# A change to a kernel

A Trainium2 kernel in Tile. Each change is traced through the code before it is run; then its result is given, and at the end why.

## The inputs

From the reference program:

~~~python
D_MODEL = 2048
BATCH = 1
SEQ = 512
DEPTH = 1
D_MIX = D_MODEL
GLA_HEADS = 4
GLA_DK = 64
GLA_DV = 128
GLA_GATE_RANK = 16
GLA_GATE_NORMALIZER = 16.0
HGRN_HEADS = 4
HGRN_DK = 128
HGRN_DV = 128
MLA_HEADS = 8
MLA_Q_RANK = 512
MLA_KV_RANK = 512
MLA_NOPE = 128
MLA_ROPE = 64
MLA_DV = 128
ROPE_THETA = 10000.0
D_FF = -(-8 * D_MODEL // (3 * 256)) * 256
CHUNK = 64
Q_BLOCK = 128
EPS = 1e-6
IN_SIZES = (
    GLA_HEADS * GLA_DK,
    GLA_HEADS * GLA_DK,
    GLA_HEADS * GLA_DV,
    GLA_GATE_RANK,
    GLA_HEADS * GLA_DV,
    HGRN_HEADS * HGRN_DK,
    HGRN_HEADS * HGRN_DK,
    HGRN_HEADS * HGRN_DV,
    HGRN_HEADS * HGRN_DV,
    MLA_Q_RANK,
    MLA_KV_RANK,
    MLA_ROPE,
)
D_IN = sum(IN_SIZES)
kernel_name = "hybrid_gla_hgrn2_mla_sandwich_trunk"
_first_inputs = setup_inputs
_narrow_inputs = setup_inputs
~~~

The reference program's inputs, by name, type and shape:

~~~text
x: float32 [1, 512, 2048]
positions: int32 [1, 512]
attn_pre_norm: float32 [1, 2048]
w_in: float32 [1, 2048, 4688]
gla_gate_w2: float32 [1, 16, 256]
gla_gate_b: float32 [1, 256]
gla_out_norm: float32 [1, 128]
hgrn_lb_logits: float32 [1, 512]
hgrn_out_norm: float32 [1, 128]
mla_q_norm: float32 [1, 512]
mla_wq_b: float32 [1, 512, 1536]
mla_kv_norm: float32 [1, 512]
mla_wkv_b: float32 [1, 512, 2048]
mla_out_norm: float32 [1, 1024]
w_out: float32 [1, 2048, 2048]
attn_post_norm: float32 [1, 2048]
ffn_pre_norm: float32 [1, 2048]
w_gate: float32 [1, 2048, 5632]
w_up: float32 [1, 2048, 5632]
w_down: float32 [1, 5632, 2048]
ffn_post_norm: float32 [1, 2048]
~~~

## The kernel

This version passes the check below. Parts that the changes do not touch are left out, as marked.

~~~python
from contextlib import ExitStack
import numpy as np
import concourse.bass as bass
import concourse.tile as tile
from concourse import mybir
F32 = mybir.dt.float32
F32R = mybir.dt.float32r
I32 = mybir.dt.int32
U8 = mybir.dt.uint8
AF = mybir.ActivationFunctionType
ALU = mybir.AluOpType
PSUM = bass.MemoryType.PSUM
P = 128
S = 512
D = 2048
KT = D // P
DFF = 5632
FT = DFF // P
EPS = 1e-6
NTT = S // P
NU = 62
NMIX = 15
NEXT = 22
NR = 3
NHU = 30
NEA = 8
NPRE = 26
NUNIT = FT
NLAST = 6
NWARM = 0
LEVELS = (64, 32, 16, 8, 4, 2, 1)
O_GQ, O_GK, O_GV, O_GLOW, O_GOUT = 0, 256, 512, 1024, 1040
O_HQ, O_HF, O_HI, O_HOUT = 1552, 2064, 2576, 3088
O_QC, O_KVC, O_KPE = 3600, 4112, 4624
C_PRE, C_POST, C_FFN = 0, 16, 32
C_MQ, C_MKV, C_MO = 48, 52, 56
C_GO, C_HO, C_LB, C_GB = 64, 65, 66, 70
C_INVF, C_SGN = 72, 73
NCC = 74
TWO_PI = 2.0 * np.pi
M23 = float(1.5 * 2 ** 23)
M34 = float(1.5 * 2 ** 34)
def _bits12(v):
    m, e = np.frexp(v)
    return float(np.ldexp(np.floor(m * 4096.0), e - 12))
CW1 = _bits12(TWO_PI)
CW2 = _bits12(TWO_PI - CW1)
CW3 = float(np.float32(TWO_PI - CW1 - CW2))
class Net:
    def __init__(self, tc, t, out):
        self.tc = tc
        self.nc = tc.nc
        self.t = t
        self.out = out
        self.uid = 0
    def nm(self, s):
        self.uid += 1
        return f"{s}{self.uid}"
    def u(self, dt=F32):
        return self.U.tile([P, 512], dt, tag="u", name=self.nm("u"))
    def mx(self, dt=F32):
        return self.M.tile([P, 512], dt, tag="m", name=self.nm("m"))
    def sm(self, n=4, dt=F32):
        return self.C.tile([P, 8], dt, tag="small", name=self.nm("sm"), bufs=20)[:, :n]
    def acc(self):
        return self.PA.tile([P, 512], F32, tag="acc", name=self.nm("acc"))
    def aux(self):
        return self.PX.tile([P, 512], F32, tag="aux", name=self.nm("aux"))
    def hp(self, off=40000):
        return self.tc.high_priority(off)
    def wload(self, src, n=1024):
        st = self.R.tile([P, 1024], F32, tag="ws", name=self.nm("ws"), bufs=NR)[:, :n]
        self.nc.sync.dma_start(st, src)
        return st
    def whi(self, st, n=1024):
        h = self.R.tile([P, 1024], F32R, tag="wh", name=self.nm("wh"), bufs=NR)[:, :n]
        self.nc.scalar.activation(h, st, AF.Copy)
        return h
    def wlo(self, st, h, n=1024, pool=0):
        nc = self.nc
        lo = self.R.tile([P, 1024], F32R, tag="wl", name=self.nm("wl"), bufs=NR)[:, :n]
        d = n - pool
        nc.vector.tensor_tensor(lo[:, :d], st[:, :d], h[:, :d], op=ALU.subtract)
        if pool:
            nc.gpsimd.tensor_tensor(lo[:, d:], st[:, d:], h[:, d:], op=ALU.subtract)
        return lo
    def wsplit(self, src, n=1024):
        with self.hp():
            st = self.wload(src, n)
            h = self.whi(st, n)
            return h, self.wlo(st, h, n)
    def mm3(self, ps, ah, al, bh, bl, start, stop):
        mm = self.nc.tensor.matmul
        mm(ps, lhsT=ah, rhs=bh, start=start, stop=False)
        mm(ps, lhsT=ah, rhs=bl, start=False, stop=False)
        mm(ps, lhsT=al, rhs=bh, start=False, stop=stop)
    def split(self, src, hi=None, lo=None, alloc=None):
        alloc = alloc or self.u
        hi = alloc(F32R) if hi is None else hi
        lo = alloc(F32R) if lo is None else lo
        self.nc.scalar.activation(hi, src, AF.Copy)
        self.nc.vector.tensor_tensor(lo, src, hi, op=ALU.subtract)
        return hi, lo
    def gemm_fm(self, w, blk, xs, evac, ps=None):
        nk = len(xs)
        ps = ps or [self.acc(), self.acc()]
        for kc in range(nk // 4):
            wh, wl = self.wsplit(w[blk, kc])
            for k4 in range(4):
                k = kc * 4 + k4
                xh, xl = xs[k]
                for c in range(2):
                    sl = slice(k4 * 256 + c * P, k4 * 256 + (c + 1) * P)
                    self.mm3(ps[c], wh[:, sl], wl[:, sl], xh, xl, k == 0, k == nk - 1)
        with self.hp():
            for c in range(2):
                evac(c, ps[c])
    def gemm_tm(self, w, blk, xs, evac):
        nk = len(xs)
        ps = [self.acc() for _ in range(NTT)]
        for kc in range(nk // 2):
            wh, wl = self.wsplit(w[blk, kc])
            for k2 in range(2):
                k = kc * 2 + k2
                xh, xl = xs[k]
                ws = slice(k2 * 512, (k2 + 1) * 512)
                for tt in range(NTT):
                    ts = slice(tt * P, (tt + 1) * P)
                    self.mm3(ps[tt], xh[:, ts], xl[:, ts], wh[:, ws], wl[:, ws],
                             k == 0, k == nk - 1)
        with self.hp():
            for tt in range(NTT):
                evac(tt, ps[tt])
    def rstd(self, ss, n, cols, eng=None):
        nc = self.nc
        eng = eng or nc.vector
        v = self.sm(cols)
        nc.vector.tensor_scalar(v, ss, 1.0 / n, EPS, op0=ALU.mult, op1=ALU.add)
        ii = self.sm(cols, I32)
        nc.vector.tensor_scalar(ii, v.bitcast(I32), 1, None, op0=ALU.logical_shift_right)
        y = self.sm(cols)
        nc.vector.tensor_scalar(y.bitcast(I32), ii, -1.0, 1597463007.0,
                                op0=ALU.mult, op1=ALU.add)
        w = self.sm(cols)
        eng.tensor_scalar(v, v, -0.5, None, op0=ALU.mult)
        for _ in range(3):
            eng.tensor_tensor(w, y, y, op=ALU.mult)
            eng.tensor_tensor(w, w, v, op=ALU.mult)
            if eng is nc.vector:
                eng.scalar_tensor_tensor(y, w, 1.5, y, op0=ALU.add, op1=ALU.mult)
            else:
                eng.tensor_scalar(w, w, 1.5, None, op0=ALU.add)
                eng.tensor_tensor(y, y, w, op=ALU.mult)
        return y
    def colsum(self, sqs, ps=None):
        ps = self.aux()[:, :NTT] if ps is None else ps
        for tt in range(NTT):
            for i, sq in enumerate(sqs):
                self.nc.tensor.matmul(ps[:, tt:tt + 1], lhsT=sq[:, tt * P:(tt + 1) * P],
                                      rhs=self.one, start=i == 0, stop=i == len(sqs) - 1)
        return ps
    def bcast(self, r):
        ps = self.aux()
        for tt in range(NTT):
            self.nc.tensor.matmul(ps[:, tt * P:(tt + 1) * P],
                                  lhsT=r[:, tt:tt + 1].broadcast_to([P, P]),
                                  rhs=self.ident, start=True, stop=True)
        return ps
    def colrms(self, sqs, n):
        return self.rstd(self.colsum(sqs), n, NTT)
    def run(self, ctx):
        tc, nc, t = self.tc, self.nc, self.t
        E = ctx.enter_context
        self.C = E(tc.tile_pool(name="cst", bufs=1))
        self.R = E(tc.tile_pool(name="ring", bufs=1))
        self.U = E(tc.tile_pool(name="uni", bufs=NU))
        self.PA = E(tc.tile_pool(name="pacc", bufs=4, space=PSUM))
        self.PX = E(tc.tile_pool(name="paux", bufs=4, space=PSUM))
        nc.scalar.preload_act_table_set("natural_log_exp_and_others")
        self.consts()
        with tc.tile_pool(name="mix", bufs=NMIX) as self.M:
            c = lambda shape, dt, name: self.M.tile(shape, dt, name=name, bufs=1)
            self.rmask = c([P, 512], F32, "rmask")
            self.causal = c([P, 640], F32, "causal")
            self.w2 = c([P, 256], F32, "w2")
            self.rbx = c([P, 512], F32, "rbx")
            self.kph = c([P, 512], F32R, "kph")
            self.kpl = c([P, 512], F32R, "kpl")
            self.mixer()
        with tc.tile_pool(name="ec", bufs=1, reuse_waits="tile") as self.EC:
            self.wout()
        with tc.tile_pool(name="ext", bufs=NEXT, reuse_waits="tile") as self.M:
            self.down()
    def consts(self):
        nc, t = self.nc, self.t
        c = lambda shape, dt, name: self.C.tile(shape, dt, name=name)
        self.col = c([P, NCC], F32, "col")
        with self.hp():
            nc.sync.dma_start(self.col, t["cols"])
        self.ident = c([P, P], F32, "ident")
        nc.scalar.dma_start(self.ident, t["ident"])
        self.one = c([P, 1], F32, "one")
        nc.gpsimd.memset(self.one, 1.0)
        self.lmask = c([P, 7 * 64], U8, "lmask")
    def g(self, i):
        return self.col[:, i:i + 1]
    def load_xk(self, k):
        nc, t = self.nc, self.t
        with self.hp():
            st = self.mx()
            nc.sync.dma_start(st, t["xT"][k])
            xh, xl = self.u(F32R), self.u(F32R)
            nc.scalar.activation(xh, st, AF.Copy, scale=self.g(C_PRE + k))
            nc.vector.scalar_tensor_tensor(xl, st, self.g(C_PRE + k), xh,
                                           op0=ALU.mult, op1=ALU.subtract)
            self.x.append((xh, xl))
        if k == 0:
            self.xss = st
            nc.scalar.activation(st, st, AF.Square)
        else:
            nc.scalar.activation(st, st, AF.Square)
            (nc.vector if k % 2 else nc.gpsimd).tensor_tensor(self.xss, self.xss, st, op=ALU.add)
    def wfirst(self, src):
        nc = self.nc
        r = [self.R.tile([P, 1024], dt, tag=tag, name=self.nm(tag), bufs=NR)
             for dt, tag in ((F32, "ws"), (F32R, "wh"), (F32R, "wl"))]
        for k in range(4):
            st, h, lo = (v[:, k * 256:(k + 1) * 256] for v in r)
            with self.hp():
                nc.sync.dma_start(st, src[:, k * 256:(k + 1) * 256])
                nc.scalar.activation(h, st, AF.Copy)
                nc.vector.tensor_tensor(lo, st, h, op=ALU.subtract)
            self.load_xk(k)
        return r[1], r[2]
    def first_blocks(self, w, evac):
        nc, t = self.nc, self.t
        self.x = []
        wz = self.mx(F32R)
        nc.vector.memset(wz.bitcast(F32), 0.0)
        wp = self.aux()
        for i in range(NWARM):
            nc.tensor.matmul(wp, lhsT=wz[:, :P], rhs=wz, start=True, stop=True)
        ps = [[self.acc(), self.acc()] for _ in range(2)]
        for kc in range(KT // 4):
            for b in range(2):
                if kc == 0 and b == 0:
                    wh, wl = self.wfirst(w[b, kc])
                else:
                    wh, wl = self.wsplit(w[b, kc])
                if b == 1 and kc < 3:
                    for k in range(kc * 4 + 4, kc * 4 + 8):
                        self.load_xk(k)
                for k4 in range(4):
                    k = kc * 4 + k4
                    xh, xl = self.x[k]
                    for c in range(2):
                        sl = slice(k4 * 256 + c * P, k4 * 256 + (c + 1) * P)
                        self.mm3(ps[b][c], wh[:, sl], wl[:, sl], xh, xl, k == 0, k == KT - 1)
        self.rx = self.C.tile([P, NTT], F32, name="rx")
        with self.hp():
            nc.vector.tensor_copy(self.rx, self.colrms([self.xss], D))
            nc.scalar.copy(self.rbx, self.bcast(self.rx))
        for b in range(2):
            for c in range(2):
                evac(c, ps[b][c])
        lm = self.mx(I32)[:, :7 * 64]
        nc.sync.dma_start(lm, t["lmask"])
        nc.vector.tensor_copy(self.lmask, lm)
        nc.sync.dma_start(self.rmask, t["rmask"])
        nc.sync.dma_start(self.causal, t["causal"])
        nc.sync.dma_start(self.w2[64:80, :], t["w2"])
    def mixer(self):
        nc, t = self.nc, self.t
        wf, wt = t["wf"], t["wt"]
        def scaled(dst, fn=None, mul=None):
            def ev(c, ps):
                o = self.u()
                dst.append(o)
                if mul is None:
                    nc.vector.tensor_tensor(o, ps, self.rbx, op=ALU.mult)
                else:
                    nc.vector.scalar_tensor_tensor(o, ps, mul, self.rbx,
                                                   op0=ALU.mult, op1=ALU.mult)
                if fn is not None:
                    nc.scalar.activation(o, o, fn)
            return ev
        def tokmaj(dst, fn=AF.Copy):
            def ev(tt, ps):
                o = self.u()
                dst.append(o)
                nc.scalar.activation(o, ps, fn, scale=self.rx[:, tt:tt + 1])
            return ev
        hf, hq, hi, gk, gq, gv, qc, kvc = ([] for _ in range(8))
        self.first_blocks(wf, scaled(hf))
        for b in range(2, 4):
            self.gemm_fm(wf, b, self.x, scaled(hq, AF.Silu))
        self.gemm_tm(wt, 0, self.x, tokmaj(hi))
        self.prep_lb()
        y = [None] * 16
        done = []
        def hgrn(h):
            k, b = self.hgrn_prep(h, hf[h])
            yield
            yield from self.gla_group(hq[h], k, b, 1.0, [(hi, h, 0, P, 4 + h)], done)
        def gla(p):
            b = self.gla_prep(p, kpe)
            yield
            yield from self.gla_group(gq[p], gk[p], b, 1.0 / 16.0,
                                      [(gv, 2 * p, 0, 64, 2 * p),
                                       (gv, 2 * p + 1, 64, 128, 2 * p + 1)], done)
        def weave(*gens):
            gens = list(gens)
            while gens:
                for g in list(gens):
                    if next(g, 0) == 0:
                        gens.remove(g)
        weave(hgrn(0), hgrn(1))
        weave(hgrn(2), hgrn(3))
        kpe = self.low80()
        self.gemm_fm(wf, 4, self.x, scaled(gk))
        self.gemm_fm(wf, 5, self.x, scaled(gq, None, 0.125))
        self.gemm_tm(wt, 1, self.x, tokmaj(gv))
        self.qz = [self.u() for _ in range(4)]
        self.nqz = 0
        for z in self.qz:
            nc.gpsimd.memset(z, 0.0)
        weave(gla(0), gla(1))
        del self.qz
        for b in range(6, 8):
            self.gemm_fm(wf, b, self.x, scaled(qc))
        for b in range(8, 10):
            self.gemm_fm(wf, b, self.x, scaled(kvc))
        self.rope_tables()
        self.rope_k(kpe)
        self.lat_norm(qc, C_MQ)
        self.lat_norm(kvc, C_MKV)
        gates = {}
        for b in (3, 2):
            gates[b] = []
            self.gemm_tm(wt, b, self.x, tokmaj(gates[b], AF.Silu))
        del self.x
        kvn = [self.split(x) for x in kvc]
        qn = [self.split(x) for x in qc]
        def finish():
            for idx, o, r in done:
                sg = gates[2 + idx // 4]
                hs = slice(idx % 4 * P, (idx % 4 + 1) * P)
                for c in range(NTT):
                    cs = slice(c * P, (c + 1) * P)
                    nc.vector.scalar_tensor_tensor(o[:, cs], o[:, cs], r[:, c:c + 1],
                                                   sg[c][:, hs], op0=ALU.mult, op1=ALU.mult)
                y[idx] = o
        self.finish = finish
        self.mla(qn, kvn, y)
        self.y = y
        self.wps2 = {b: [self.aux(), self.aux()] for b in range(2)}
        for kc in range(2, 4):
            for b in range(2):
                self.wout_chunk(y, b, kc, self.wps2[b])
    def prep_lb(self):
        nc = self.nc
        lg = self.col[:, C_LB:C_LB + 4]
        c = lambda n: self.C.tile([P, 4], F32, name=n)
        e, lb, self.lba, self.lbc, self.lbn = c("lbe"), c("lbv"), c("lba"), c("lbc"), c("lbn")
        nc.vector.tensor_tensor(e, lg, lg, op=ALU.subtract)
        nc.scalar.activation(e, e, AF.Exp)
        nc.vector.reciprocal(lb, e)
        nc.vector.tensor_tensor(e, e, lb, op=ALU.mult)
        nc.vector.tensor_tensor(lb, e, e, op=ALU.subtract)
        nc.vector.tensor_scalar(self.lba, lb, 1e-18, None, op0=ALU.max)
        nc.scalar.activation(self.lba, self.lba, AF.Ln)
        nc.vector.tensor_scalar(e, lb, 0.0, -1e30, op0=ALU.is_le, op1=ALU.mult)
        nc.vector.tensor_tensor(self.lba, self.lba, e, op=ALU.add)
        nc.scalar.activation(self.lbc, lb, AF.Ln, scale=-1.0, bias=1.0)
        nc.vector.tensor_scalar(self.lbn, self.lba, -1.0, None, op0=ALU.mult)
    def softlog(self, src, bias=0.0):
        nc = self.nc
        l = self.mx()
        nc.scalar.activation(l, src, AF.Abs, bias=bias)
        nc.scalar.activation(l, l, AF.Exp, scale=-1.0)
        nc.scalar.activation(l, l, AF.Ln, bias=1.0)
        return l
    def scan(self, lg):
        b = self.mx()
        self.nc.vector.tensor_tensor_scan(b, self.rmask, lg, 0.0, op0=ALU.mult, op1=ALU.add)
        return b
    def hgrn_prep(self, h, x):
        nc = self.nc
        l = self.softlog(x)
        nc.vector.scalar_tensor_tensor(x, x, 0.0, l, op0=ALU.min, op1=ALU.subtract)
        nc.vector.tensor_scalar(x, x, self.lbc[:, h:h + 1], None, op0=ALU.add)
        l2 = self.softlog(x, self.lbn[:, h:h + 1])
        nc.vector.scalar_tensor_tensor(l, x, self.lba[:, h:h + 1], l2, op0=ALU.max, op1=ALU.add)
        b = self.scan(l)
        nc.scalar.activation(x, l, AF.Exp)
        nc.vector.tensor_scalar(x, x, -1.0, 1.0, op0=ALU.mult, op1=ALU.add)
        return x, b
    def low80(self):
        nc, t = self.nc, self.t
        ps = self.acc()
        for kc in range(2):
            wh, wl = self.wsplit(t["w80"][kc], 640)
            for k8 in range(8):
                k = kc * 8 + k8
                sl = slice(k8 * 80, (k8 + 1) * 80)
                self.mm3(ps[:80, :], wh[:, sl], wl[:, sl], *self.x[k], k == 0, k == KT - 1)
        o = self.u()
        with self.hp():
            nc.vector.tensor_tensor(o[:80], ps[:80], self.rbx[:80], op=ALU.mult)
        return o
    def gla_prep(self, p, low):
        nc = self.nc
        ps = self.aux()
        nc.tensor.matmul(ps, lhsT=self.w2[64:80, p * P:(p + 1) * P], rhs=low[64:80, :],
                         start=True, stop=True)
        z = self.mx()
        nc.scalar.activation(z, ps, AF.Identity, bias=self.g(C_GB + p))
        l = self.softlog(z)
        nc.vector.scalar_tensor_tensor(z, z, 0.0, l, op0=ALU.min, op1=ALU.subtract)
        return self.scan(z)
    def gla_group(self, q, k, b, esc, heads, done):
        nc = self.nc
        mm = nc.tensor.matmul
        nh = len(heads)
        A = []
        for (_, _, p0, p1, _) in heads:
            ps = self.aux()
            for c in range(NTT):
                cs = slice(c * P, (c + 1) * P)
                mm(ps[:, cs], lhsT=k[p0:p1, cs], rhs=q[p0:p1, cs], start=True, stop=True)
            a = self.mx()
            nc.vector.tensor_tensor(
                a.rearrange("p (c i) -> p c i", c=NTT), ps.rearrange("p (c i) -> p c i", c=NTT),
                self.ident.rearrange("p (o i) -> p o i", o=1).broadcast_to([P, NTT, P]),
                op=ALU.mult)
            A.append(a)
        pair = nh == 2
        kts = [self.mx(), self.mx()]
        for li, s in enumerate(LEVELS):
            nb = S // (2 * s)
            v3 = lambda ap: ap.rearrange("p (n t s) -> p n t s", n=nb, t=2)
            bv = v3(b)
            ref = bv[:, :, 0, s - 1:s].broadcast_to([P, nb, s])
            d = self.mx()
            dv = v3(d)
            nc.vector.tensor_tensor(dv[:, :, 1, :], bv[:, :, 1, :], ref, op=ALU.subtract)
            if s > 1:
                nc.vector.tensor_tensor(dv[:, :, 0, :], ref, bv[:, :, 0, :], op=ALU.subtract)
                nc.scalar.activation(d, d, AF.Exp, scale=esc)
                kt = kts[li % 2]
            else:
                nc.scalar.activation(dv[:, :, 1, :], dv[:, :, 1, :], AF.Exp, scale=esc)
                kt = k
            if li < 2:
                nc.gpsimd.tensor_tensor(kt, k, d, op=ALU.mult)
            elif s > 1:
                nc.gpsimd.tensor_tensor(v3(kt)[:, :, 0, :], v3(k)[:, :, 0, :], dv[:, :, 0, :],
                                        op=ALU.mult)
            m = P - s
            if pair:
                qt = self.qz[self.nqz % len(self.qz)]
                self.nqz += 1
                for h in range(2):
                    hs = slice(64 * h, 64 * h + 64)
                    c3 = lambda ap: ap[hs].rearrange("p (c n) s -> p c n s", c=NTT)
                    nc.vector.tensor_tensor(
# ... lines 467 to 474 left out
            else:
                qt = self.M.tile([P, 256], F32, tag="qt", name=self.nm("qt"), bufs=4)
# ... lines 477 to 505 left out
        for c in range(3):
            nc.tensor.transpose(ps[:, c * P:(c + 1) * P], d[:, c * P:(c + 1) * P], self.ident)
        kt = self.mx()
        nc.scalar.copy(kt[:, :n3], ps[:, :n3])
# ... lines 510 to 543 left out
    def rope_tables(self):
# ... lines 545 to 547 left out
        V = nc.vector
# ... lines 549 to 565 left out
    def rope(self, x, p1, y):
        nc = self.nc
        xs = self.mx()
        for b in range(0, p1, 64):
            nc.scalar.copy(xs[b:b + 32], x[b + 32:b + 64])
            nc.scalar.copy(xs[b + 32:b + 64], x[b:b + 32])
        nc.gpsimd.tensor_tensor(xs[:p1], xs[:p1], self.sinT[:p1], op=ALU.mult)
        nc.vector.tensor_tensor(y[:p1], x[:p1], self.cosT[:p1], op=ALU.mult)
        nc.vector.tensor_tensor(y[:p1], y[:p1], xs[:p1], op=ALU.add)
    def rope_k(self, low):
        nc = self.nc
        y = self.mx()
        self.rope(low, 64, y)
        nc.scalar.copy(y[64:128], y[0:64])
        self.split(y, self.kph, self.kpl)
# ... lines 581 to 593 left out
    def mla(self, qn, kvn, y):
# ... lines 595 to 603 left out
                def ev_v(tt, ps):
                    o = self.u()
                    nc.scalar.copy(o, ps)
                    v.append(o)
# ... lines 608 to 661 left out
        def transp(s, nk):
            pt = self.aux()
            for c in range(0, nk, P):
                nc.tensor.transpose(pt[:, c:c + P], s[:, c:c + P], self.ident)
            pT = self.mx()
            nc.scalar.copy(pT[:, :nk], pt[:, :nk])
            return pT
# ... lines 669 to 695 left out
        NUN = 8 * NTT
# ... lines 697 to 710 left out
    def wout_chunk(self, y, b, kc, ps, ts=slice(0, S)):
        wh, wl = self.wsplit(self.t["wo"][b, kc])
        for k4 in range(4):
            k = kc * 4 + k4
            yh, yl = y[k]
            for c in range(2):
                sl = slice(k4 * 256 + c * P, k4 * 256 + (c + 1) * P)
                self.mm3(ps[c][:, ts], wh[:, sl], wl[:, sl], yh[:, ts], yl[:, ts],
                         k % 8 == 0, k % 8 == 7)
    def wout_pre(self, y):
        nc = self.nc
        for i in range(8):
            ps = self.aux()
            for c in range(NTT):
                cs = slice(c * P, (c + 1) * P)
                nc.tensor.transpose(ps[:, cs], y[i][:, cs], self.ident)
            gain = self.g(C_GO if i < 4 else C_HO)
            hi, lo = self.u(F32R), self.u(F32R)
# ... lines 729 to 736 left out
    def wout(self):
# ... lines 738 to 740 left out
        with ExitStack() as ea:
            self.M = ea.enter_context(tc.tile_pool(name="ea", bufs=NEA, reuse_waits="tile"))
# ... lines 743 to 753 left out
    def ev(self):
        return self.EC.tile([P, 256], F32, tag="ev", name=self.nm("ev"), bufs=5)
    def gv(self):
        return self.EC.tile([P, 512], F32, tag="g", name=self.nm("g"), bufs=4)
    def bridge(self, q01, ea):
        tc, nc, t, y = self.tc, self.nc, self.t, self.y
        H = (slice(0, 256), slice(256, 512))
        tt_ = nc.vector.tensor_tensor
        x2d, hd, pcd = t["x2d"], t["hd"], t["pcd"]
        ss = self.C.tile([P, 16], F32, name="ss2")
# ... lines 764 to 766 left out
        hq = lambda: self.M.tile([P, 256], F32, tag="hq", name=self.nm("hq"), bufs=12)
        rm = [self.EC.tile([P, 256], F32, name=f"rm{i}") for i in range(2)]
        r2 = [self.EC.tile([P, 256], F32, name=f"r2{i}") for i in range(2)]
        def at(d, i, f, *args):
            d.setdefault(i, []).append((f, args))
        def ocolsum():
            rs["o"] = self.colsum([self.ssum])
        def orstd():
            rs["o"] = self.rstd(rs["o"], 1024, NTT)
        def obcast():
            rs["o"] = self.bcast(rs["o"])
        def ocopy():
            self.rbm = self.u()
            nc.scalar.copy(self.rbm, rs["o"])
        def ofix(k):
            m, q = self.ms[k], q01[k // 2][k % 2]
            nc.gpsimd.tensor_tensor(q, q, self.rbm, op=ALU.mult)
            nc.gpsimd.tensor_tensor(m, m, q, op=ALU.add)
            sq = mss if k == 0 else q
            nc.scalar.activation(sq, m, AF.Square)
            if k:
                nc.gpsimd.tensor_tensor(mss, mss, sq, op=ALU.add)
        def wout_mm(b, kc, hf):
            def f(wh, wl):
                if kc % 2 == 0:
                    al = self.aux if kc else self.acc
                    ps[b, hf, kc // 2] = al()[:, :256], al()[:, :256]
                p = ps[b, hf, kc // 2]
                for k4 in range(4):
                    k = kc * 4 + k4
                    yh, yl = y[k]
                    for c in range(2):
                        sl = slice(k4 * 256 + c * P, k4 * 256 + (c + 1) * P)
                        self.mm3(p[c], wh[:, sl], wl[:, sl], yh[:, H[hf]], yl[:, H[hf]],
                                 k % 8 == 0, k % 8 == 7)
            return f
        def evac(b, hf):
            if hf == 0:
                self.ms += [self.u(), self.u()]
            m = [self.ms[2 * b + c][:, H[hf]] for c in range(2)]
            for c in range(2):
                tt_(m[c], ps[b, hf, 1][c], self.rbm[:, H[hf]], op=ALU.mult)
            for c in range(2):
                tt_(m[c], m[c], ps[b, hf, 0][c], op=ALU.add)
            sqs[b, hf] = []
            for c in range(2):
                sq = hq()
                nc.scalar.activation(sq, self.ms[2 * b + c][:, H[hf]], AF.Square)
                if b < 7:
                    nc.gpsimd.tensor_tensor(mss[:, H[hf]], mss[:, H[hf]], sq, op=ALU.add)
                sqs[b, hf].append(sq)
        def colsum(hf):
            p = self.aux()
            for i in range(2):
                tt = 2 * hf + i
                ws = [mss[:, tt * P:(tt + 1) * P]]
                ws += [q[:, i * P:(i + 1) * P] for q in sqs[7, hf]]
                for j, wq in enumerate(ws):
                    nc.tensor.matmul(p[:, i:i + 1], lhsT=wq, rhs=self.one,
                                     start=j == 0, stop=j == len(ws) - 1)
            rs[hf] = p[:, :2]
        def rstd(hf):
            rs[hf] = self.rstd(rs[hf], D, 2)
        def bcast(hf):
            p = self.aux()
            for i in range(2):
                nc.tensor.matmul(p[:, i * P:(i + 1) * P],
                                 lhsT=rs[hf][:, i:i + 1].broadcast_to([P, P]),
                                 rhs=self.ident, start=True, stop=True)
            rs[hf] = p[:, :256]
        def rcopy(dst, hf):
            nc.scalar.copy(dst[hf], rs[hf])
        xr = {}
        def xload(hf, k):
            xr[k] = hq()
            nc.sync.dma_start(xr[k], t["xT"][k][:, H[hf]])
        def xk(hf, k):
            m, x = self.ms[k][:, H[hf]], xr.pop(k)
            nc.vector.scalar_tensor_tensor(m, m, self.g(C_POST + k), rm[hf],
                                           op0=ALU.mult, op1=ALU.mult)
            nc.gpsimd.tensor_tensor(m, x, m, op=ALU.add)
        trp = {}
        def tr(kq, tt):
            p = trp[kq, tt] = self.aux()
            for k4 in range(4):
                nc.tensor.transpose(p[:, k4 * P:(k4 + 1) * P],
                                    self.ms[kq * 4 + k4][:, tt * P:(tt + 1) * P], self.ident)
        def trout(kq, tt):
            p = trp.pop((kq, tt))
            o, q = self.mx(), self.mx()
            nc.scalar.copy(o, p)
            nc.sync.dma_start(x2d[tt, kq], o)
            nc.scalar.activation(q, o, AF.Square, accum_out=ss[:, 4 * tt + kq:4 * tt + kq + 1])
        def rstd2(hf):
            r = self.sm(2)
            nc.vector.reduce_sum(r, ss[:, 8 * hf:8 * hf + 8].rearrange("p (t k) -> p t k", t=2),
                                 axis=mybir.AxisListType.X)
            rs[hf] = self.rstd(r, D, 2)
        A = {n: [None] * 8 for n in ("A11", "A12", "A22", "S1", "S2", "S3", "S4")}
        def asplit(n, k, x):
            a = A[n][k] = self.u(F32R)
            nc.scalar.activation(a[:, :256], x, AF.Copy)
            at(pre_, cur[0] + 1, tt_, a[:, 256:], x, a[:, :256], ALU.subtract)
        def uk(hf, k):
            m = self.ms[k][:, H[hf]]
            nc.vector.scalar_tensor_tensor(m, m, self.g(C_FFN + k), r2[hf],
                                           op0=ALU.mult, op1=ALU.mult)
            if hf == 0:
                asplit(("A11", "A12")[k // 8], k % 8, m)
# ... lines 876 to 896 left out
        def tmp():
            return self.EB.tile([P, 1024], F32, tag="wt", name=self.nm("wt"), bufs=4)
        def tdiff(u, o, a, b):
            d = un[u]
            d[o] = tmp()
            tt_(d[o], d[a], d[b], op=ALU.subtract)
        def early(u, n):
            if n < 3:
                un[u][SRC[n]] = self.wload(wgu[u, n - 1])
            elif n == 6:
                tdiff(u, "t2", "22", "t1")
            elif n == 7:
                tdiff(u, "t3", "22", "12")
            elif n == 3:
                tdiff(u, "t4", "t2", "21")
        def raws(u):
# ... lines 913 to 915 left out
            for q in (2, 3):
                st = self.EB.tile([P, 1024], F32, tag="wsx", name=self.nm("wsx"), bufs=3)
                nc.sync.dma_start(st, wgu[u, q])
                d["12" if q == 2 else "22"] = st
            if u < NPRE:
                d["21"] = self.wload(wgu[u, 1])
                d["p1"], d["g"] = self.ev(), self.gv()
                nc.sync.dma_start(d["p1"], pcd[u, 0])
                nc.sync.dma_start(d["g"][:, :256], pcd[u, 1])
        SRC = {1: "11", 2: "21", 6: "t2", 7: "t3", 5: "t1", 3: "22", 4: "t4"}
        KIND = {1: "A11", 2: "A12", 3: "S4", 4: "A22", 5: "S1", 6: "S2", 7: "S3"}
        def prod(u, n, pre):
            def f(wh, wl):
                cnt[0] += 1
                p = (self.acc if pre or cnt[0] % 2 else self.aux)()[:, :256]
                for k in range(8):
                    a, c = A[KIND[n]][k], slice(k * P, (k + 1) * P)
                    self.mm3(p, wh[:, c], wl[:, c], a[:, :256], a[:, 256:], k == 0, k == 7)
                un[u][n] = p
            return f
        def pevac(u, n, pre):
            d = un[u]
            p = d.pop(n)
            if n == 1:
                d["p1"] = self.ev()
                nc.scalar.copy(d["p1"], p)
                if pre:
                    nc.sync.dma_start(pcd[u, 0], d["p1"])
            elif n == 2:
                if pre:
                    tt_(d["p1"], p, d["p1"], op=ALU.add)
                    nc.sync.dma_start(pcd[u, 1], d["p1"])
                else:
                    d["g"] = self.gv()
# ... lines 950 to 965 left out
        def hout(u):
            d = un[u]
            tt_(d["v"], d["v"], d["g"], op=ALU.mult)
            nc.sync.dma_start(hd[u], d["v"])
            un[u] = None
        items = [(lambda b=b, kc=kc: self.wload(t["wo"][b, kc]), wout_mm(b, kc, hf), 256)
                 for hf in range(2) for b in range(2, 8) for kc in range(4)]
        NB = 24
# ... lines 974 to 1027 left out
        for i in range(len(items) + 2):
# ... lines 1029 to 1036 left out
            if i + 5 == npre:
                nt = npre - 2
                ea.close()
                self.EB = ea.enter_context(tc.tile_pool(name="eb", bufs=1, reuse_waits="tile"))
# ... lines 1041 to 1052 left out
    def down(self):
        nc, t = self.nc, self.t
        hs = []
        def load(k):
            h = self.u() if k < NHU else self.mx()
            nc.sync.dma_start(h, t["hd"][k])
            hs.append(h)
        for k in range(4):
            load(k)
        gr, x2 = [], {}
        def loads():
            for i in range(4):
                gr.append(self.u())
                nc.scalar.dma_start(gr[i], t["grow"][:, i * 512:(i + 1) * 512].broadcast_to([P, 512]))
            for tt in range(NTT):
                for c in range(4):
                    x2[tt, c] = self.u()
                    nc.scalar.dma_start(x2[tt, c], t["x2d"][tt, c])
        fg, ssc = {}, {}
        def evac(p, tt, ps):
            if p == 0:
                ssc[tt] = self.C.tile([P, 4], F32, name=f"ssc{tt}")
            for c in range(2):
                cc = p * 2 + c
                f = self.u()
                nc.scalar.activation(f, ps[c], AF.Square, accum_out=ssc[tt][:, cc:cc + 1])
                nc.vector.tensor_tensor(f, ps[c], gr[cc], op=ALU.mult)
                fg[tt, cc] = f
        for p in range(2):
# ... lines 1082 to 1107 left out
            for tt in range(NTT):
# ... lines 1109 to 1116 left out
                for cc in range(4):
                    nc.vector.scalar_tensor_tensor(fg[tt, cc], fg[tt, cc], r, x2[tt, cc],
                                                   op0=ALU.mult, op1=ALU.add)
                    nc.sync.dma_start(self.out[tt * P:(tt + 1) * P, cc * 512:(cc + 1) * 512],
                                      fg[tt, cc])
def _fm(w, cols=None):
    if cols is not None:
        w = w[:, cols]
    k, n = w.shape
    return np.ascontiguousarray(
        w.reshape(k // 512, 4, P, n // 256, 256).transpose(3, 0, 2, 1, 4)
    ).reshape(n // 256, k // 512, P, 1024)
def _tm(w, cols):
    w = w[:, cols]
    k, n = w.shape
    return np.ascontiguousarray(
        w.reshape(k // 256, 2, P, n // 512, 512).transpose(3, 0, 2, 1, 4)
    ).reshape(n // 512, k // 256, P, 1024)
def _r(a, n):
    return np.arange(a, a + n)
def _layout(i):
# ... lines 1138 to 1168 left out
    T = lambda n: f[n][0].reshape(-1, P).T
    invf = np.float32(10000.0) ** (-np.arange(0, 64, 2, dtype=np.float32) / np.float32(64.0))
    sgn = np.where(np.arange(P) % 64 < 32, -1.0, 1.0).astype(np.float32)
    a["cols"] = np.ascontiguousarray(np.concatenate([
        T("attn_pre_norm"), T("attn_post_norm"), T("ffn_pre_norm"), T("mla_q_norm"),
        T("mla_kv_norm"), T("mla_out_norm"), T("gla_out_norm"), T("hgrn_out_norm"),
        T("hgrn_lb_logits"), T("gla_gate_b"), np.tile(invf, 4)[:, None], sgn[:, None]], axis=1))
    a["ident"] = np.eye(P, dtype=np.float32)
    j = np.arange(P)[:, None]
    ii = np.arange(64)[None, :]
# ... lines 1179 to 1184 left out
def kernel(**inputs):
# ... lines 1186 to 1189 left out
    t = {n: nc.dram_tensor(n + "_in", v.shape, mybir.dt.from_np(v.dtype),
                           kind="ExternalInput").ap() for n, v in arrays.items()}
    for n, shape in (("x2d", (4, 4, P, 512)), ("hd", (FT, P, 512)), ("pcd", (NPRE, 2, P, 256))):
        t[n] = nc.dram_tensor(n, shape, F32, kind="Internal").ap()
    out = nc.dram_tensor("out_y", (S, D), F32, kind="ExternalOutput").ap()
# ... lines 1195 to 1199 left out
~~~

## The check

Each version is built for the chip and then run in the instruction-level simulator with its race detector on. The run must end, and the outputs must be finite and agree with the reference within bounds. A version can fail by a data race, a semaphore race, a deadlock, NaN or inf, wrong values, a read of memory that it has not written, or a refusal by the build. The simulator fills memory that was never written with NaN and refuses most reads of bytes that still belong to an earlier tile. Tile gives a tile its slot at its first write; tiles of one tag take their slots in the order in which the code first writes them, while other ready work may be reordered; a deadlock over slots is found when the kernel is built.

## Change 1, to the kernel above

~~~diff
--- before.py
+++ after.py
@@ -27,7 +27,7 @@
 NPRE = 26
 NUNIT = FT
 NLAST = 6
-NWARM = 0
+NWARM = 4
 LEVELS = (64, 32, 16, 8, 4, 2, 1)
 O_GQ, O_GK, O_GV, O_GLOW, O_GOUT = 0, 256, 512, 1024, 1040
 O_HQ, O_HF, O_HI, O_HOUT = 1552, 2064, 2576, 3088
@@ -198,7 +198,6 @@
         with self.hp():
             nc.sync.dma_start(self.col, t["cols"])
         self.ident = c([P, P], F32, "ident")
-        nc.scalar.dma_start(self.ident, t["ident"])
         self.one = c([P, 1], F32, "one")
         nc.gpsimd.memset(self.one, 1.0)
         self.lmask = c([P, 7 * 64], U8, "lmask")
@@ -226,11 +225,14 @@
              for dt, tag in ((F32, "ws"), (F32R, "wh"), (F32R, "wl"))]
         for k in range(4):
             st, h, lo = (v[:, k * 256:(k + 1) * 256] for v in r)
+            if k == 0:
+                self.load_xk(0)
             with self.hp():
                 nc.sync.dma_start(st, src[:, k * 256:(k + 1) * 256])
                 nc.scalar.activation(h, st, AF.Copy)
                 nc.vector.tensor_tensor(lo, st, h, op=ALU.subtract)
-            self.load_xk(k)
+            if k:
+                self.load_xk(k)
         return r[1], r[2]
     def first_blocks(self, w, evac):
         nc, t = self.nc, self.t
@@ -256,6 +258,7 @@
                     for c in range(2):
                         sl = slice(k4 * 256 + c * P, k4 * 256 + (c + 1) * P)
                         self.mm3(ps[b][c], wh[:, sl], wl[:, sl], xh, xl, k == 0, k == KT - 1)
+        nc.sync.dma_start(self.ident, t["ident"])
         self.rx = self.C.tile([P, NTT], F32, name="rx")
         with self.hp():
             nc.vector.tensor_copy(self.rx, self.colrms([self.xss], D))
~~~

### Trace

1. Hunks in order.
 - `NWARM = 4`: the loop in `first_blocks` now issues four matmuls on `wp` (one aux PSUM tile, one bank) reading `wz` (tag "m", F32R).
 - `consts`: the load of `self.ident` on the scalar queue is removed.
 - `wfirst`: for k = 0, `self.load_xk(0)` moves ahead of the weight quarter; for k = 1..3 the order is unchanged. Touches tags "m", "u", "ws", "wh", "wl", and list `self.x`.
 - `first_blocks`: `nc.sync.dma_start(self.ident, t["ident"])` is added after the kc loop, before `colrms`.

2. Warm matmuls: `nc.tensor.matmul(wp, lhsT=wz[:, :P], rhs=wz, start=True, stop=True)`. Shapes: lhsT [128,128], rhs [128,512], output [128,512] fp32 = 2 KiB, one bank. Both operands are F32R, as in `mm3`. Is `wz` written? `nc.vector.memset(wz.bitcast(F32), 0.0)` covers all 512 columns through an fp32 view of the same tile. Zeros are identical in either dtype. The read follows that write in program order, so Tile adds the wait.

3. Could the build object that an F32R matmul operand was produced through an F32 view? The other F32R tiles are written by instructions whose output dtype is F32R: `xh`, `h`, `lo`. Here the memset's output is the F32 bitcast. A rounding rule for F32R producers would concern this line, and the Trainium skill does not state one. The printed code elsewhere gives no F32R operand written as F32, so this remains an open possibility, not a finding. A zero needs no rounding in any case.

4. Values: start=True on each of the four, so each overwrites; 0·0 = 0, finite. `wp` is never read afterwards. Its release depends on its accessors, the memset-free matmuls on TensorE. Does an unread PSUM tile block its slot? Paux has four slots; the release follows the last matmul, which needs only `wz`. The next aux users are `colsum` and `bcast`, so at most three of four are in use. Four matmuls into one bank by the same engine at the same array tile are in order, which the Trainium skill's PSUM page gives as issue-order landing for matmuls.

5. Tag "m" slots: NMIX = 15. Before the change `wz` already took one slot by its memset, first written before any `st`. Now its release waits on the four matmuls, which wait only on the memset. The `st` tiles: k = 0 stays as `self.xss` until `colrms`; the others are released after their square and add. No cycle.

6. `wfirst` order. `r` tiles are created first, but their first writes for k = 0 now follow `load_xk(0)`. Different tags from "m" and "u", so no tag's own order changes: "ws", "wh", "wl" first writes are still the first of their tags; "u" gets xh0, xl0, then xh1. Loop by hand: k=0: x0 load, split, append, then square into `st` and `self.xss = st`, then weight columns 0:256. k=1: columns 256:512, then x1. k=3: columns 768:1024, then x3. So `self.x` has indices 0..3 in order, each appended exactly once (`if k == 0` and `if k:` are disjoint).

7. Name shadowing: in `wfirst`, `st` is a local of that function; `load_xk` has its own `st`. `st, h, lo` are assigned before the `if`, used after it, untouched. `load_xk(0)` reads `self.g(C_PRE + 0)`, from `self.col`, loaded in `consts`. That DMA is traced before the read, so the dependency holds.

8. Identity: who reads it before the new load? `bcast` uses `rhs=self.ident`, called as `self.bcast(self.rx)` after `colrms`, which is after the new line. Before it, in `run`: the act-table preload, `consts`, the mask tile allocations, then `mixer`, whose first work is `first_blocks`. In that function before the new line: memset, warm matmuls, `wfirst`, `wsplit`, `load_xk`, `mm3`. None names `self.ident`. `gla_group`, transposes and the bridge come later. So every read is traced after the write and gets a RAW wait.

9. Does `hp()` let `bcast` overtake the ident DMA, which is outside it? Priority orders only ready work; the traced dependency keeps `bcast` behind the DMA. Could the lower-priority load starve? It needs no ring slot: `ident` is a bufs=1 constant with its own name, so it depends on nothing earlier. No cycle can form.

10. Pool C placement: `ident` gets its slot at the later first write, its own name and 512 bytes; the total of C is unchanged. The DMA moves from scalar to sync, both hardware-descriptor queues, a plain fp32 copy of [128,128]. `rx` and the small tiles use other tags, so the order change cannot make one wait on another.

11. Weighing: the values are unchanged, as the reordering touches no arithmetic and the warm result is discarded. The riskiest new access is the F32R matmul read of `wz`, closed by `nc.vector.memset(wz.bitcast(F32), 0.0)` before it; the moved identity is closed by its position before `self.bcast(self.rx)`. The residue is a builder check on F32R producers. The forecast is that the version passes.

Verdict before the run: it passes the check (chance of passing: 84 in 100).

### Result

The version passed the check.

## Why change 1 passed

A near version read memory that it had not written, or went out of bounds:

~~~text
RuntimeError: Attempt to read data for sbuf tensor ident_73 (id: 7) accessed memory that's uninitialized
~~~

From that version to this one:

~~~diff
--- before.py
+++ after.py
@@ -259,4 +259,5 @@
                         sl = slice(k4 * 256 + c * P, k4 * 256 + (c + 1) * P)
                         self.mm3(ps[b][c], wh[:, sl], wl[:, sl], xh, xl, k == 0, k == KT - 1)
+        nc.sync.dma_start(self.ident, t["ident"])
         self.rx = self.C.tile([P, NTT], F32, name="rx")
         with self.hp():
@@ -266,5 +267,4 @@
             for c in range(2):
                 evac(c, ps[b][c])
-        nc.sync.dma_start(self.ident, t["ident"])
         lm = self.mx(I32)[:, :7 * 64]
         nc.sync.dma_start(lm, t["lmask"])
~~~

The most fragile place is the identity. The change deletes `nc.scalar.dma_start(self.ident, t["ident"])` from `consts`, so the first reader must come after the new load. That reader is `bcast`, whose matmul has `rhs=self.ident`; it is called by `nc.scalar.copy(self.rbx, self.bcast(self.rx))` in `first_blocks`. The new `nc.sync.dma_start(self.ident, t["ident"])` stands before `self.rx` and that call, so the read is traced after the write and Tile makes the matmul wait, high priority or not.

The near version had the same load after the `evac` loop, behind `bcast`. A read traced before its writer has no write to depend on. The message names `ident_73`, read uninitialized; the message does not name the instruction, but the matmul in `bcast` is the only reader of `self.ident` between the two places of the load. The rule comes from the code's trace order and the message.

The other edits hold too. `wz` is zeroed by `nc.vector.memset(wz.bitcast(F32), 0.0)` before the four warm matmuls, and nothing reads `wp`. In `wfirst` the two `load_xk` calls are exclusive, so `self.x` still fills in order 0 to 3.

The trace in hindsight. Steps 8 and 9 decided it: no printed reader of `self.ident` precedes the new load, and the traced dependency holds `bcast` behind it despite `hp()`. The near run bears on this directly: with the load behind that call, the read met unwritten bytes. Step 3 left open a builder objection to an F32R operand zeroed through an F32 view; the pass settles that for this build and simulator only, and a run on the chip is not run. Step 11 ranked the `wz` read as the riskiest access and the identity second, while the near run shows that the identity's position could fail. No step rested on left-out lines.

To carry over. When a constant's load is moved later, find its first reader in the order in which the code is traced, calls inside helpers such as `bcast` included, and check that the load stands before it; a high-priority block does not change that dependency.
